# A change to a kernel

A Trainium2 kernel in raw Bass. Each change is traced through the code before it is run; then its result is given, and at the end why.

## The inputs

From the reference program:

~~~python
D_MODEL = 1024
BATCH = 1
SEQ = 512
DEPTH = 2
CHUNK = 128
RET_HEADS = 4
RET_QK_DIM = 128
RET_V_DIM = 256
RET_QK_WIDTH = RET_HEADS * RET_QK_DIM
RET_V_WIDTH = RET_HEADS * RET_V_DIM
GMLP_GROUPS = 4
GMLP_WIDTH = D_MODEL
GMLP_GROUP_DIM = GMLP_WIDTH // GMLP_GROUPS
POOL_WINDOWS = (2, 4, 8, 16)
POOL_GROUPS = 4
POOL_WIDTH = D_MODEL
POOL_GROUP_DIM = POOL_WIDTH // POOL_GROUPS
N_BRANCH = 3
BRANCH_WIDTH = D_MODEL
D_FF = 4 * D_MODEL
N_MOD = 6
ROPE_BASE = 10000.0
EPS = 1e-6
SPLITS = (RET_QK_WIDTH, RET_QK_WIDTH, RET_V_WIDTH, RET_V_WIDTH,
          GMLP_WIDTH, GMLP_WIDTH, POOL_WIDTH, N_BRANCH * D_MODEL)
D_IN = 2 * RET_QK_WIDTH + 2 * RET_V_WIDTH + 2 * GMLP_WIDTH + POOL_WIDTH + N_BRANCH * D_MODEL
N_A_LAYERS = DEPTH // 2
N_B_LAYERS = DEPTH - N_A_LAYERS
A_HEADS = 16
A_HEAD_DIM = D_MODEL // A_HEADS
A_QKV_WIDTH = 3 * A_HEADS * A_HEAD_DIM
Q_BLOCK = 128
B_GROUPS = ((128, 1), (512, 4), (2048, 16))
B_N_GROUPS = len(B_GROUPS)
B_HEADS_PER_GROUP = 8
def setup_inputs(seed=0):
    out = dict(first_inputs(seed))
    for name, value in second_inputs(seed + 1).items():
        if name != "x":
            out[name + "_2"] = value
    return out
def setup_inputs(seed=0):
    import zlib
    import numpy as np
    out = dict(_drawn_inputs(seed))
    spreads = {}
    factors = {'norm1': 4.821,
     'norm2': 3.449,
     'bs_gmlp': 2.72,
     'vnorm_gmlp': 8.0,
     'b_pool': 29.19,
     'kv_norm_g_2': 3.232,
     'ffn_conv_b_2': 2.869}
    for name, (base, spread) in spreads.items():
        noise = np.random.default_rng([zlib.crc32(name.encode()), seed]).standard_normal(out[name].shape)
        drawn = base * np.exp(spread * noise) if base else spread * noise
        out[name] = __import__('jax').numpy.asarray(drawn.astype(out[name].dtype))
    for name, factor in factors.items():
        out[name] = (out[name] * factor).astype(out[name].dtype)
    return out
~~~

## The kernel

This version passes the check below. Parts that the changes do not touch are left out, as marked.

~~~python
from contextlib import ExitStack, contextmanager
import numpy as np
import concourse.bass as bass
from concourse import mybir
F32 = mybir.dt.float32
F32R = mybir.dt.float32r
I32 = mybir.dt.int32
ACT = mybir.ActivationFunctionType
ALU = mybir.AluOpType
AX = mybir.AxisListType
P = 128
S = 512
D = 1024
KT = D // P
TT = S // P
LAYERS = 2
R_HEADS, R_V = 4, 256
A_HEADS = 16
FF2 = 2816
SLABS = (8, 8, 6)
EPS = 1e-6
NEG = -1e30
RING = 4
# ... lines 24 to 26 left out
N_ADA = 6 * D // P
N_FIRST = 16
FIRST_ON_PE = (1,)
FIRST_MOD = (8, 0, None, 9, 10, 2, 11, 3, 12, 4, 13, 5, 14, 6, 15, 7)
FIRST_SHIFT = tuple(n for n, m in enumerate(FIRST_MOD) if m is None)
# ... lines 32 to 35 left out
FFN2_TILES = 2 * sum(SLABS) + 8 * len(SLABS)
TILES = LAYERS * LAYER_TILES + (16 + 8 + 8 + FFN2_TILES) + (12 + 12 + 12 + 4 + FFN2_TILES)
C_ID, C_ONES, C_FOLD, C_CAUSAL, C_EDGE = 0, P, 2 * P, 3 * P, 4 * P
# ... lines 39 to 45 stand in the diff
class Count:
    def __init__(self, start=0):
        self.n, self.off = start, None
    def value(self, back=0):
        return self.n - back if self.off is None else self.off + (self.n - back)
    def next(self, k=1):
        self.n += k
        return self.value()
# ... lines 54 to 61 left out
        for c, _, off, k in saved:
            c.off = i * k if off is None else off + i * k
        yield i
        for c, n, _, k in saved:
# ... lines 66 to 68 left out
def build(nc, stream, first, xT, cvec, pos, consts, decay, tables, vec1, ws, bs, vec2, wf, outT):
    with ExitStack() as ctx:
        def sb(name, shape, dt=F32):
            return ctx.enter_context(nc.sbuf_tensor(name, shape, dt))
        def sem(name):
            return ctx.enter_context(nc.semaphore(name))
# ... lines 75 to 88 left out
        A, B, M = act3[:, 0:KT], act3[:, KT:2 * KT], act3[:, 2 * KT:3 * KT]
        st = sb("st", [P, 4, S])
        with nc.sbuf_tensor("tabR", [P, 4, S], F32R) as tabR:
            pass
        tab = sb("tab", [P, 3072])
        with nc.sbuf_tensor("scrR", [P, 1280], F32R) as scrR:
            pass
        scr = sb("scr", [P, 1280])
        cst = sb("cst", [P, C_ALL])
        v1 = sb("v1", [P, LAYERS * V_ALL])
        v2 = sb("v2", [P, W_ALL])
# ... lines 100 to 102 left out
        cs = sb("cs", [P, 3, 8])
# ... lines 104 to 107 left out
        stat = sb("stat", [P, 16])
        pb = ctx.enter_context(nc.psum_tensor("pb", [P, 8, S], F32))
        dec = tab[:, 0:2048].rearrange("p (h s) -> p h s", h=R_HEADS)
        cosT, sinT = tab[:, 2048:2560], tab[:, 2560:3072]
        dist, tri = tab[:, 2048:3072], tab[:, 2560:3072]
        wsT = scr[:, 0:512].rearrange("p (g t) -> p g t", g=4)
        bsb = scr[:, 512:1024].rearrange("p (g t) -> p g t", g=4)
        ident, fold = cst[:, C_ID:C_ID + P], cst[:, C_FOLD:C_FOLD + 16]
        zT = tab[:, 0:S]
        rows = tab[:, S:2 * S]
# ... lines 118 to 123 stand in the diff
        sT_at = [0, 512, 896, 1152]
        Osq = [yF[:, h * 2 * S:(h + 1) * 2 * S] for h in range(2)]
        r_head = lambda h: yF[:, (4 + h % 2) * S:(5 + h % 2) * S]
# ... lines 127 to 136 left out
        edgeA = st[:, 1]
# ... lines 138 to 209 left out
        r_tok = stat[:, 8:12]
# ... lines 211 to 218 left out
        half_full = sem("half_full")
        token_full = sem("token_full")
        bank_free = sem("bank_free")
# ... lines 222 to 227 stand in the diff
        layer_done = sem("layer_done")
        c_act = sem("c_act")
        r_turned = sem("r_turned")
        c_in = sem("c_in")
        x_in = [sem(f"x_in{n}") for n in range(4)]
# ... lines 233 to 239 stand in the diff
        h_pool = sem("h_pool")
        dec_in = sem("dec_in")
        c_spread = sem("c_spread")
        c_seen = sem("c_seen")
        ws_seen = sem("ws_seen")
        ws_in = sem("ws_in")
        trig_arg = sem("trig_arg")
        trig = sem("trig")
# ... lines 248 to 253 left out
        squared = sem("squared")
        sq_sum = sem("sq_sum")
        rs_ready = sem("rs_ready")
        rs_full = sem("rs_full")
        summed = sem("summed")
        rooted = sem("rooted")
# ... lines 260 to 336 left out
        def _(sp):
            freed = Count()
            def into_ring(n):
                sp.wait_ge(lo_ready, freed.next())
                sp.dma_start(raw[:, n % RING], stream[n]).then_inc(landed[n % RING], 16)
# ... lines 342 to 351 stand in the diff
            into_ring(0)
            into_place(3, 4)
# ... lines 354 to 359 left out
            sp.dma_start(cst[:, C_FOLD:C_EDGE], consts[:, C_FOLD:C_EDGE]).then_inc(fold_in, 16)
            early = 3 * RING
            for n in range(RING, early):
                into_ring(n)
                if n == early - 4:
                    sp.dma_start(tab[:, 0:2048], decay).then_inc(dec_in, 16)
            with repeat(sp, (TILES - early) // RING, {freed: RING}) as i:
                for s in range(RING):
                    sp.wait_ge(lo_ready, freed.next())
                    sp.dma_start(raw[:, s], stream[bass.ds(i * RING + (early + s), 1)].rearrange("a p c -> (a p) c")
                                 ).then_inc(landed[s], 16)
            for half, n, size in OUTS:
                c = HALF[half]
                sp.wait_ge(out_ready, KT * half + n + size)
                sp.dma_start(outT[:, n:n + size, c], act3[:, n:n + size, c]).then_inc(out_done, 16)
            sp.wait_ge(out_done, 16 * len(OUTS))
# ... lines 376 to 382 stand in the diff
                for k in range(1, KT - 2):
                    pool.wait_ge(squared, sq.next())
                    pool.tensor_tensor(A[:, 0], A[:, 0], A[:, k], ALU.add)
                    pool.drain()
                for k, c, full in ((KT - 2, HALF[0], 1), (KT - 2, HALF[1], 0), (KT - 1, HALF[1], 1)):
                    pool.wait_ge(squared, sq.next(2 if k == KT - 2 and not full else 1))
                    pool.tensor_tensor(A[:, 0, c], A[:, 0, c], A[:, k, c], ALU.add)
# ... lines 390 to 392 left out
            def sum_last():
                pool.wait_ge(squared, sq.next())
                for k in range(1, KT - 3):
                    pool.wait_ge(squared, sq.next())
                    pool.tensor_tensor(A[:, 0], A[:, 0], A[:, k], ALU.add)
                    pool.drain()
                for half, c in enumerate(HALF):
                    for k in (KT - 3,) if half else (KT - 3, KT - 2):
                        pool.wait_ge(squared, sq.next(2 if half else 1))
# ... lines 402 to 404 left out
            def sum_all(double=False, split=False):
                for k in range(KT):
                    pool.wait_ge(squared, sq.next(2 if double else 1))
# ... lines 408 to 412 left out
                if split:
                    pool.sem_inc(late_added, 1)
                    pool.wait_ge(late_rounded, lr.next())
                    pool.tensor_tensor(sumL, A[:, 0], sumH.bitcast(F32), ALU.subtract)
                    pool.drain()
                pool.sem_inc(sq_sum, 1)
            sq.next(KT)
            for k in range(POOL_RESTS):
                if k < RING:
                    pool.wait_ge(hi_ready, k + 1)
                    pool.tensor_tensor(lo[:, k], raw[:, k], hi[:, k].bitcast(F32), ALU.subtract)
                    pool.drain().then_inc(lo_ready, 1)
# ... lines 425 to 430 stand in the diff
                pool.dma_start(scr[:, 512:1024], bs[span(l, 1)].to_broadcast([P, 512])).then_inc(ws_in, 16)
                pool.wait_ge(ws_in, vecs.next(32))
                pool.sem_inc(ws_seen, 1)
# ... lines 434 to 450 left out
            pool.wait_ge(layer_done, 1 + LAYERS)
# ... lines 452 to 470 left out
            pool.wait_ge(y_ready, 56 * LAYERS + 8)
# ... lines 472 to 491 left out
            for p in range(B_PAIRS):
                if p >= 2:
                    pool.wait_ge(b_total, p - 1)
                for u in (1, 2):
                    for hp in range(2):
                        pool.wait_ge(bT_exp, 2 * (4 * p + u) + hp + 1)
                        total = summed_B(p, hp)
                        if u == 1:
                            first, second = (yF[:, (2 * n + hp) * S:(2 * n + hp + 1) * S] for n in range(2))
# ... lines 501 to 514 left out
        def _(pe):
# ... lines 516 to 519 left out
            on, ss, rs, squares, rounded = Count(1), Count(), Count(), Count(), Count()
            pe.sem_inc(tile_done, 4)
            pe.sem_inc(o_full, 1)
# ... lines 523 to 568 left out
            def spread_c():
                for k in range(KT):
                    ins = pe.matmul(pb[:, 6 + k // 4, k % 4 * P:(k % 4 + 1) * P], cs[:, 1, k:k + 1].to_broadcast([P, P]),
                                    ident, start=True, stop=True)
# ... lines 573 to 579 left out
            def tiles_N(groups, aH, aL, ada=False):
                with repeat(pe, groups, {tiles: RING + 4 * ada, banks: RING}):
                    for s in range(RING):
                        pe.wait_ge(lo_ready, tiles.next(5 if ada and s == 3 else 1))
                        for t in range(TT):
# ... lines 585 to 592 left out
                            if s == RING - 1 and t < TT - 1:
                                ins.then_inc(token_full, 1)
                        ins.then_inc(tile_done, 1)
# ... lines 596 to 606 stand in the diff
                for j in range(KT):
# ... lines 608 to 632 stand in the diff
                        pe.matmul(pb[:, s], w_of[:, s, k * P:(k + 1) * P], a[:, k],
                                  start=k == 0 and w_of is hi and a is hH, stop=False)
                def rounded_in(k):
# ... lines 636 to 641 left out
                keep_busy(4, RING)
# ... lines 643 to 734 left out
            def half_sums(half):
                pe.wait_ge(sq_sum, ss.next())
                pe.wait_ge(squared, squares.next(2 if half else KT))
# ... lines 738 to 741 left out
                ins.then_inc(summed, 1)
            def half_spread(half):
                pe.wait_ge(rs_ready, rs.next())
# ... lines 745 to 748 left out
                ins.then_inc(rs_full, 1)
# ... lines 750 to 757 left out
            def final_mean(half):
                pe.wait_ge(sq_sum, ss.next())
                for k in (0, KT - 2, KT - 1) if half else (0, KT - 1):
                    if k:
                        pe.wait_ge(squared, squares.next((2 if k == KT - 2 else 1) if half else KT))
                    ins = pe.matmul(pb[:, 4 + half, HALF[0]], meanF.to_broadcast([P, P]), A[:, k, HALF[half]],
                                    start=k == 0, stop=k == KT - 1)
                ins.then_inc(summed, 1)
# ... lines 766 to 800 left out
            def late_sums():
                pe.wait_ge(sq_sum, ss.next())
                squares.next(8)
                column_of(0, A[:, 0], True, True).then_inc(summed, 1)
# ... lines 805 to 808 left out
            def second_of_two():
                column_of(1, B[:, 0], False, True).then_inc(summed, 1)
            def late_mean():
                pe.wait_ge(sq_sum, ss.next())
                squares.next(8)
                pe.matmul(pb[:, 5], meanR[:].to_broadcast([P, P]), sumH, start=True, stop=False)
                pe.matmul(pb[:, 5], meanR[:].to_broadcast([P, P]), sumL, start=False, stop=True).then_inc(summed, 1)
            def late_spread(double=False):
                pe.wait_ge(rs_ready, rs.next())
                for n, r in enumerate((r_tok, r_first)[0:1 + double]):
                    for t in range(TT):
                        ins = pe.matmul(pb[:, 5 + n, t * P:(t + 1) * P], r[:, t:t + 1].to_broadcast([P, P]), ident,
                                        start=True, stop=True)
                ins.then_inc(rs_full, 1)
            def gated_pairs(ada=False):
                with repeat(pe, 4, {tiles: RING + 4 * ada, banks: RING}):
                    for s in range(RING):
                        if s % 2:
# ... lines 827 to 832 stand in the diff
            first_norm()
            for l in range(LAYERS):
# ... lines 835 to 843 left out
                v_tok = act3[:, KT:2 * KT].rearrange("p (j a) s -> p j (a s)", j=TT)
# ... lines 845 to 864 left out
                def square_sum(h):
# ... lines 866 to 869 left out
                    pe.matmul(pb[:, mean_bank(h)], onesR[:].to_broadcast([P, P]), sqL(h), start=False, stop=True
                              ).then_inc(summed, 1)
# ... lines 872 to 1073 left out
            def values_A(p):
                last = p == A_HEADS // 2 - 1
# ... lines 1076 to 1244 left out
        def _(act):
# ... lines 1246 to 1249 left out
            act.sem_inc(bank_free, 4)
# ... lines 1251 to 1267 left out
            def to_st(s, scale=1.0, bias=0.0, func=ACT.Identity, bank=None):
                act.wait_ge(st_free, stf.next())
                b = s if bank is None else bank
                act.activation(st[:, s:s + 1], pb[:, b:b + 1], func, bias=bias, scale=scale).then_inc(bank_free, 1)
            def tiles_T(n, drain, uses_st=True, last=False, peel=False, ada=False, x_steps={}):
# ... lines 1273 to 1302 left out
            sums = Count()
            def square(k):
                act.activation(act3[:, at(k)], x[:, at(k)], ACT.Square).then_inc(squared, 1)
            def root(a=0, b=4):
                act.wait_ge(summed, sums.next())
                act.activation(stat[:, 8 + a:8 + b], pb[:, 4, a:b], ACT.Sqrt, bias=epsc, scale=1.0 / D).then_inc(rooted, 1)
            xa, hs = Count(), Count()
            def to_x_halved(shift, peel=False):
                def square_of(k, c):
                    act.wait_ge(x_added, xa.next())
                    act.activation(A[:, k, c], x[:, k, c], ACT.Square).then_inc(squared, 1)
                def rounded(half, k):
                    c = HALF[half]
                    act.wait_ge(h_scaled, hs.next())
                    act.activation(hH[:, k, c], st[:, k % 4, c], ACT.Identity, bias=shift[:, k:k + 1]).then_inc(h_rounded, 1)
# ... lines 1318 to 1341 left out
            def to_late(dst, gain, double=False, second=None):
                def work(k):
                    act.wait_ge(x_added, xa.next())
                    act.activation(dst[:, k], x[:, k], ACT.Identity, bias=0.0, scale=gain[:, k:k + 1]).then_inc(h_rounded, 1)
                    square(k)
                    if double:
                        act.activation(B[:, k], x[:, k], ACT.Square, scale=v2[:, W_FIN1 + k:W_FIN1 + k + 1]).then_inc(squared, 1)
# ... lines 1349 to 1352 left out
            la = Count()
            def wide_rows():
                tick(0)
                act.wait_ge(late_added, la.next())
                act.activation(sumH, A[:, 0], ACT.Copy).then_inc(late_rounded, 1)
                act.wait_ge(summed, sums.next())
                act.activation(rows, pb[:, 5], ACT.Abs_reciprocal_sqrt, bias=epsc, scale=-2.0)
                act.drain()
                act.activation(root_sq, rows, ACT.Square).then_inc(rooted, 1)
            def late_tiles(work, func=ACT.Sqrt):
                act.activation(cs[:, 2, 0:1], epsc, func)
                tick(0)
                for n in range(KT):
                    done.next()
# ... lines 1367 to 1373 stand in the diff
                if double:
                    act.wait_ge(second_mean, 1)
                    act.activation(r_tok, stat2[:, 4:8], ACT.Sqrt).then_inc(rooted, 1)
                act.wait_ge(rs_full, spreads.next())
                act.activation(rows, pb[:, 5], ACT.Copy).then_inc(r_copied, 1)
            def round_h(shift=None, tick_at=None):
                for k in range(KT):
                    if k == tick_at:
                        tick(0)
# ... lines 1383 to 1388 stand in the diff
                if k % 2 == 0:
# ... lines 1390 to 1399 stand in the diff
                act.activation(hi[:, s], raw[:, s], ACT.Copy).then_inc(hi_ready, 1)
            first_hi(0)
            for k in range(KT):
                act.wait_ge(xr_ready, k + 1)
                act.wait_ge(mod_ready, k + 1)
                scale, shift = geff[:, k:k + 1], mod[:, k:k + 1]
                act.activation(hH[:, k], A[:, k], ACT.Identity, bias=shift, scale=scale).then_inc(h_rounded, 1)
# ... lines 1407 to 1409 left out
                    act.wait_ge(h_pool, k - 3)
                act.activation(st[:, k % 4], A[:, k], ACT.Identity, bias=shift, scale=scale)
# ... lines 1412 to 1421 stand in the diff
                tiles_T(16, drain, ada=ada)
            of, means, oa = Count(1), Count(), Count()
            for l in range(LAYERS):
                def drain_to(first, func):
                    def drain(i, s):
                        act.activation(act3[:, at(i * RING + s + first), :], pb[:, s:s + 1], func
                                       ).then_inc(bank_free, 1)
                    return drain
                def drain_tok(first, func):
                    def drain(i, t):
                        act.activation(act3[:, bass.ds(i + first + 2 * t, 1), :], pb[:, t:t + 1], func
                                       ).then_inc(bank_free, 1)
# ... lines 1434 to 1443 left out
                def root_of(h):
                    act.wait_ge(summed, sums.next())
# ... lines 1446 to 1449 left out
                    act.activation(rr_head(h), r_head(h), ACT.Square).then_inc(rooted, 1)
# ... lines 1451 to 1470 left out
                act.activation(stat[:, 8:12], stat[:, 12:16], ACT.Sqrt).then_inc(rooted, 1)
                tiles_T(8, drain_to(0, ACT.Gelu_apprx_tanh), uses_st=False, ada=True)
                for n in range(KT):
# ... lines 1474 to 1477 left out
                    act.activation(A[:, n], pb[:, s], ACT.Copy).then_inc(bank_free, 1)
# ... lines 1479 to 1498 left out
            def conv_ffn(layer):
                wide_rows()
                first = 0
                for j, n in enumerate(SLABS):
                    def gate(m):
                        s = 2 * m % RING + 1
                        act.wait_ge(conv_done, cv.next())
                        act.activation(A[:, s], A[:, s], ACT.Silu).then_inc(gated, 1)
                    if j:
                        tick(0)
                    for i in range(2 * n):
# ... lines 1510 to 1519 left out
                        act.activation(A[:, s], st[:, s], ACT.Identity, scale=w, bias=b).then_inc(c_ready, 1)
                        if i % 2 == 0 and m:
                            act.wait_ge(product, pr.next())
                            act.activation(midH[:, m - 1], A[:, 2 * (m - 1) % RING], ACT.Copy).then_inc(product_hi, 1)
# ... lines 1524 to 1529 left out
            def split_hi(first):
                for n in range(8):
# ... lines 1532 to 1536 left out
                    act.activation(halved[:, first + n], st[:, s], ACT.Copy).then_inc(qk_hi, 1)
# ... lines 1538 to 1545 left out
            act.activation(lf[:, 3], lf[:, 2], ACT.Ln, bias=1.0).then_inc(e_ready, 1)
            split_hi(8)
            act.activation(cs[:, 2, 0:1], epsc, ACT.Exp)
            for g in range(2):
                for s in range(RING):
                    tick(s)
                if g:
                    act.wait_ge(max_full, 1)
                    for a in (0, 64):
                        act.activation(mRow[a:a + 16], pb[0:16, 7], ACT.Copy, scale=-1.0).then_inc(max_row, 1)
# ... lines 1556 to 1564 left out
            def exps_A(p):
                for n, (j, hp) in enumerate(A_BLOCKS):
# ... lines 1567 to 1570 left out
                    act.activation(probsA(p, hp, j), pb[:, a_bank(p, hp, j), a_col(j):a_col(j) + S - j * P], ACT.Exp,
                                   bias=negc[:, h:h + 1]).then_inc(sT_exp, 1)
# ... lines 1573 to 1593 left out
            def max_rows():
                act.wait_ge(b_max, 1)
                for a in (0, 64):
                    act.activation(cRow[a:a + 8], pb[0:8, 6], ACT.Copy, scale=-1.0).then_inc(b_max_row, 1)
                    act.activation(mRow[a:a + 8].rearrange("p (r b) -> p r b", r=4), by_residue(pb[0:8, 6]), ACT.Copy,
                                   scale=-1.0).then_inc(b_max_row, 1)
# ... lines 1600 to 1664 left out
            def final_square(k, c):
                act.wait_ge(x_added, xa.next())
                act.activation(A[:, k, c], x[:, k, c], ACT.Square).then_inc(squared, 1)
            def final_root(half):
                c = HALF[half]
                act.wait_ge(summed, sums.next())
                act.activation(root_y[:, 0, c], pb[:, 4 + half, HALF[0]], ACT.Abs_reciprocal_sqrt, bias=epsc, scale=-2.0)
                act.drain()
                act.activation(root_y[:, 1, c], root_y[:, 0, c], ACT.Square).then_inc(rooted, 1)
            act.activation(cs[:, 2, 0:1], epsc, ACT.Abs_reciprocal_sqrt)
# ... lines 1675 to 1679 left out
            for half, c in enumerate(HALF):
# ... lines 1681 to 1684 left out
        def _(dve):
            split, drained = Count(), Count(4)
            land = [Count() for _ in range(RING)]
# ... lines 1688 to 1693 stand in the diff
            def ada_sum(s, m):
                w = raw[:, s].rearrange("p (a e) -> p a e", a=2)
                dve.tensor_tensor_reduce(w, w, c_all, 1.0, 0.0, ALU.mult, ALU.add, m).then_inc(lo_ready, 1)
            four = stat[:, 0:4]
# ... lines 1698 to 1713 left out
            rf = Count()
# ... lines 1715 to 1765 left out
            roots = Count()
            def newton(bank, y, v, t, scale):
                dve.wait_ge(rooted, roots.next())
# ... lines 1769 to 1825 left out
            def rstd():
                newton(pb[:, 4, 0:4], stat[:, 8:12], stat[:, 12:16], stat[:, 4:8], 1.0 / D)
                dve.sem_inc(rs_ready, 1)
            def add_halved(gate, gain, shift, peel=False):
# ... lines 1830 to 1832 left out
                def rstd_of(half):
                    a, b = 2 * half, 2 * half + 2
                    newton(pb[:, 4, a:b], stat[:, 8 + a:8 + b], stat[:, 12 + a:12 + b], stat[:, 4 + a:4 + b], 1.0 / D)
                    dve.sem_inc(rs_ready, 1)
# ... lines 1837 to 1860 left out
                dve.wait_ge(rs_full, rf.next())
# ... lines 1862 to 1874 left out
                dve.wait_ge(rs_full, rf.next())
# ... lines 1876 to 1884 left out
            def add_to_x(n, last=False, gate=None, final=False, peel=False):
                def add(i, s):
# ... lines 1887 to 1892 left out
                    ins = dve.drain()
                    if final:
# ... lines 1895 to 1933 stand in the diff
            dve.drain()
            dve.wait_ge(c_spread, 1)
            def first_sum(n):
# ... lines 1937 to 1940 left out
                if m < 8:
                    dve.tensor_tensor_reduce(w, w, c_all, 1.0, bias[:, k:k + 1], ALU.mult, ALU.add, mod[:, k:k + 1])
# ... lines 1943 to 1945 left out
            def first_vector(k):
                first_sum(FIRST_MOD.index(8 + k))
                if k in FIRST_ON_PE:
                    dve.wait_ge(shift_full, 1)
                    dve.tensor_tensor(mod[:, k:k + 1], pb[:, SHIFT_BANK[0], 0:1], bias[:, k:k + 1], ALU.add)
                else:
# ... lines 1952 to 1961 stand in the diff
                if k:
                    first_vector(k)
# ... lines 1964 to 1966 left out
            last = KT - 1
            dve.wait_ge(h_pool, 4)
            dve.tensor_scalar(st[:, last % 4], A[:, last], geff[:, last:KT], mod[:, last:KT], ALU.mult, ALU.add)
            for k in range(POOL_RESTS, KT):
                if k < last:
                    dve.wait_ge(h_full, k + 1)
                else:
# ... lines 1974 to 1983 stand in the diff
            dve.tensor_copy(csR[:, 0], cs[:, 1])
            dve.drain()
            dve.tensor_tensor(csR[:, 1], cs[:, 1], csR[:, 0].bitcast(F32), ALU.subtract)
            dve.tensor_tensor(bpps[:], v1[:, V_BP:V_BP + 8], v1[:, V_PS:V_PS + 8], ALU.mult)
            dve.wait_ge(trig, 2)
            dve.tensor_scalar(sinT, sinT, cst[:, C_SIGN:C_SIGN + 1], None, ALU.mult)
            dve.drain()
            sc, mixed = Count(), Count()
            def merge(i, s, first):
                if s % 2 == 0:
                    return
                g, b = st[:, s - 1:s], st[:, s:s + 1]
                n = at(i * 2 + s // 2 + 16)
                if first:
# ... lines 1998 to 2019 left out
            for l in range(LAYERS):
# ... lines 2021 to 2046 left out
                def head_rstd(h):
                    r, rr = r_head(h), rr_head(h)
                    dve.wait_ge(rooted, roots.next())
# ... lines 2050 to 2069 left out
                def y_ret(i, s):
# ... lines 2071 to 2075 left out
                    dve.sem_inc(st_free, 1)
                tiles_T(8, y_ret)
                dve.wait_ge(c_spread, l + 2)
                dve.sem_inc(c_seen, 1)
# ... lines 2080 to 2091 left out
                dve.wait_ge(rooted, roots.next())
# ... lines 2093 to 2100 left out
                for t in range(TT):
                    vt = act3[:, 8 + 2 * t:10 + 2 * t].rearrange("p a s -> p (a s)")
                    dve.tensor_scalar(vt, vt, stat[:, 8 + t:9 + t], None, ALU.mult).then_inc(v_normed, 1)
# ... lines 2104 to 2119 left out
                def pool_tile(n):
                    g, src, cur = n // 2, A[:, n], A[:, n]
                    turns = [scr[:, 0:S], scr[:, S:2 * S]]
# ... lines 2123 to 2145 left out
                for g in range(4):
                    tick(g, width=TILE if g else S)
                    done.next()
                    for e in range(2):
# ... lines 2150 to 2152 left out
                        dve.sem_inc(st_free, 1)
                def last_branch(i, s):
                    if s % 2:
# ... lines 2156 to 2164 left out
                        dve.sem_inc(st_free, 2)
# ... lines 2166 to 2169 left out
                def hidden(i, s):
                        n = at(i * RING + s)
                        u = st[:, s:s + 1]
# ... lines 2173 to 2175 left out
                        dve.sem_inc(st_free, 1)
# ... lines 2177 to 2179 left out
                    tiles_T(8, hidden)
                if l < LAYERS - 1:
                    first_vectors(l + 1)
# ... lines 2183 to 2188 stand in the diff
                    dve.sem_inc(layer_done, 1)
            gt, cr, ph = Count(), Count(), Count()
            def conv_ffn(layer):
                dve.wait_ge(rooted, roots.next())
                dve.scalar_tensor_tensor(root_sq, pb[:, 5], -0.5 * EPS, root_sq, ALU.add, ALU.mult)
# ... lines 2194 to 2196 left out
                first = 0
                for j, n in enumerate(SLABS):
                    def multiplied(m):
                        s = 2 * m % RING
                        dve.wait_ge(gated, gt.next())
                        dve.tensor_tensor(A[:, s], A[:, s], A[:, s + 1], ALU.mult)
                    if j:
                        tick(0)
                    for i in range(2 * n):
# ... lines 2206 to 2208 left out
                        dve.tensor_tensor(st[:, s], pb[:, s], rows, ALU.mult).then_inc(bank_free, 1)
# ... lines 2210 to 2254 left out
            dve.drain().then_inc(rs_ready, 1)
            rf.next()
            hs = Count()
            def tiles_split(scale, hi_at, dst):
# ... lines 2259 to 2261 left out
                for n in range(8):
# ... lines 2263 to 2267 left out
                    dve.scalar_tensor_tensor(st[:, s], pb[:, s], scale, rows, ALU.mult, ALU.mult).then_inc(bank_free, 1)
# ... lines 2269 to 2328 left out
            dve.sem_inc(bank_free, 2)
# ... lines 2330 to 2343 left out
            for n in range(24):
                s, scale = n % RING, 0.125 if n < 12 else 1.0
# ... lines 2346 to 2349 left out
                if n % 12 < 4:
                    dve.scalar_tensor_tensor(act3[:, n], pb[:, s], scale, rows, ALU.mult, ALU.mult).then_inc(bank_free, 1)
# ... lines 2352 to 2377 left out
            def biased(U):
# ... lines 2379 to 2381 left out
                for hp in range(2):
# ... lines 2383 to 2385 left out
                    dve.scalar_tensor_tensor(s, d, cst[:, h:h + 1], s, ALU.mult, ALU.add).then_inc(bT_biased, 1)
            def output(p, part):
# ... lines 2388 to 2393 left out
                else:
# ... lines 2395 to 2397 left out
                    else:
                        dve.drain()
                        dve.wait_ge(y_ready, 56 * LAYERS + 8 + sum(SLABS) + 8 + p)
# ... lines 2401 to 2441 left out
            def final_rstd(half):
                r, rr = root_y[:, 0, HALF[half]], root_y[:, 1, HALF[half]]
                dve.wait_ge(rooted, roots.next())
# ... lines 2445 to 2467 left out
def constants():
    f = np.float32
    c = np.zeros((P, C_ALL), f)
    i, j = np.arange(P)[:, None], np.arange(P)[None]
    c[:, C_ID:C_ID + P] = i == j
    c[:, C_FOLD:C_FOLD + 16] = i % 16 == np.arange(16)[None]
    c[:, C_ONES:C_ONES + P] = 1
    c[:, C_CAUSAL:C_CAUSAL + P] = np.where(j > i, f(NEG), f(0))
    for g in range(4):
        w = 2 ** (g + 1)
        c[:, C_EDGE + 16 * g:C_EDGE + 16 * g + 16] = w / np.minimum(np.arange(1, 17), w)
    half = P // 2
    freq = f(10000.0) ** (-np.arange(half, dtype=f) / f(half))
    c[:, C_FREQ] = np.concatenate([freq, freq])
# ... lines 2482 to 2487 stand in the diff
    decay = np.stack([np.where(rel >= 0, np.exp(lg * np.maximum(rel, 0)), 0) for lg in log_gamma], 1).astype(f)
    t = np.zeros((P, 3 * S), f)
    q, b = np.arange(P)[None] - i, np.arange(256)[None] - P
# ... lines 2491 to 2498 left out
    return c, decay.reshape(P, 2048), t
# ... lines 2500 to 2513 left out
def kernel(**inputs):
# ... lines 2515 to 2542 left out
    wo = tiles_t(a["b_w_out_2"][0])[:, :, 0:512].reshape(4, 2, P, 512).transpose(0, 2, 1, 3).reshape(4, P, TILE)
    parts += [tiles_t(a["b_w_q_2"][0]), tiles_t(wkv[:, 0:1536]), tiles_n(wkv[:, 1536:3072]), wo, *conv_ffn(1)]
    stream = np.concatenate(parts)
    late = iter(tiles_t(a["w_ada"][0][:, 0:D])[list(FIRST_ON_PE)])
    first = np.stack([next(late) if m is None else ada[0][m] for m in FIRST_MOD])
    assert stream.shape == (TILES, P, TILE), stream.shape
    c, decay, tables = constants()
    vec1 = np.concatenate([columns(a[n][l]) for l in range(LAYERS) for n in (
        "norm1", "norm2", "b_ada", "vnorm_gmlp", "b_pool", "pool_scale")], 1)
    bf = np.ascontiguousarray(np.broadcast_to(a["a_b_f_2"][0][None], (P, 16)))
    cw, final = a["ffn_conv_w_2"], columns(a["final_norm"])
    vec2 = np.concatenate([columns(a["kv_norm_g_2"]), columns(a["mix_norm_g_2"]), columns(a["ffn_norm_g_2"]),
                           columns(a["final_norm_g_2"]), final, columns(cw), columns(a["ffn_conv_b_2"]), bf], 1)
    data = {
# ... lines 2557 to 2563 stand in the diff
        "vec2": vec2,
        "wf": np.ascontiguousarray(w[:, 3072:].reshape(KT, P, 16).transpose(1, 0, 2).reshape(P, 128)),
    }
# ... lines 2567 to 2571 left out
    return np.ascontiguousarray(r.results[0]["outT"].transpose(1, 0, 2).reshape(D, S).T)[None]
~~~

## The check

Each version is built for the chip and then run in the instruction-level simulator with its race detector on. The run must end, and the outputs must be finite and agree with the reference within bounds. A version can fail by a data race, a semaphore race, a deadlock, NaN or inf, wrong values, a read of memory that it has not written, or a refusal by the build. The simulator fills memory that was never written with NaN and refuses most reads of bytes that still belong to an earlier tile.

## Change 1, to the kernel above

~~~diff
--- before.py
+++ after.py
@@ -39,7 +39,8 @@
 C_FREQ = C_EDGE + 4 * 16
 C_SIGN, C_EPS, C_HALFPI = C_FREQ + 1, C_FREQ + 2, C_FREQ + 3
 C_SLOPE = C_FREQ + 4
-C_ALL = C_SLOPE + 24
+C_MEAN = C_SLOPE + 24
+C_ALL = C_MEAN + 1
 V_N1, V_N2, V_ADA, V_GAIN, V_BP, V_PS, V_ALL = 0, 8, 16, 64, 72, 80, 88
 W_KV, W_MIX, W_FFN, W_FIN, W_FIN1, W_CW, W_CB, W_BF, W_ALL = 0, 8, 24, 40, 48, 56, 56 + 264, 56 + 352, 56 + 368
 UP = 2 * FF2 // P
@@ -118,6 +119,8 @@
         ones, causal = cst[:, C_ONES:C_ONES + P], cst[:, C_CAUSAL:C_CAUSAL + P]
         edge = cst[:, C_EDGE:C_EDGE + 64].rearrange("p (g t) -> p g t", g=4)
         epsc = cst[:, C_EPS:C_EPS + 1]
+        mean_col, one_row = cst[:, C_MEAN:C_MEAN + 1], cst[0:1, C_SIGN:C_SIGN + 1]
+        first_root, first_rows = tab[:, 0:S], tab[:, S:2 * S]
         Mf = act3[:, 2 * KT:3 * KT].rearrange("p k s -> p (k s)")
         sT = [Mf[:, h * 1280:(h + 1) * 1280] for h in range(2)]
         rT = Mf[:, 2560:3072]
@@ -222,6 +225,9 @@
         st_free = sem("st_free")
         setup_in = sem("setup_in")
         pos_in = sem("pos_in")
+        pos_row = sem("pos_row")
+        pos_spread = sem("pos_spread")
+        fill_ready = sem("fill_ready")
         vec_in = sem("vec_in")
         tab_in = sem("tab_in")
         ws_ready = sem("ws_ready")
@@ -233,7 +239,7 @@
         freq_in = sem("freq_in")
         fold_in = sem("fold_in")
         vec1_in = sem("vec1_in")
-        half_squares = sem("half_squares")
+        pair_squares = sem("pair_squares")
         mod_ready = sem("mod_ready")
         xr_ready = sem("xr_ready")
         h_full = sem("h_full")
@@ -342,10 +348,6 @@
             def into_place(a, b):
                 for m in range(a, b):
                     sp.dma_start(first_at(m), first[m]).then_inc(first_in[m], 16)
-            sp.dma_start(cs[:, 0], cvec).then_inc(c_in, 16)
-            sp.dma_start(scr[:, 0:S].bitcast(I32), pos).then_inc(pos_in, 16)
-            sp.dma_start(cst[:, C_EDGE:C_ALL], consts[:, C_EDGE:C_ALL]).then_inc(freq_in, 16)
-            sp.dma_start(cst[:, 0:C_FOLD], consts[:, 0:C_FOLD]).then_inc(setup_in, 16)
             for n in range(4):
                 sp.dma_start(x[:, 2 * n:2 * n + 2], xT[:, 2 * n:2 * n + 2]).then_inc(x_in[n], 16)
             into_place(0, 3)
@@ -376,7 +378,6 @@
         @block.gpsimd
         def _(pool):
             pool.dma_start(v1[:], vec1).then_inc(vec1_in, 16)
-            pool.dma_start(v2[:], vec2).then_inc(vec_in, 16)
             banks, layers, vecs, sq, osq, osr, lr = Count(4), Count(), Count(), Count(), Count(), Count(), Count()
             def sum_squares():
                 pool.wait_ge(squared, sq.next())
@@ -425,6 +426,7 @@
                 pool.wait_ge(h_full, k + 1)
                 pool.tensor_tensor(hL[:, k], st[:, k % 4], hH[:, k].bitcast(F32), ALU.subtract)
                 pool.drain().then_inc(h_pool, 1)
+            pool.dma_start(v2[:], vec2).then_inc(vec_in, 16)
             for l in range(LAYERS):
                 pool.wait_ge(layer_done, layers.next())
                 pool.dma_start(scr[:, 0:512], ws[span(l, 1)].rearrange("a p c -> (a p) c")).then_inc(ws_in, 16)
@@ -596,11 +598,6 @@
             def keep_busy(n, bank=7):
                 for _ in range(n):
                     pe.matmul(pb[:, bank, 0:P], ident, ones, start=True, stop=True)
-            def column_sums(k, first, last):
-                for t in range(TT):
-                    ins = pe.matmul(pb[:, 4, t:t + 1], A[:, k, t * P:(t + 1) * P], ones[:, 0:1],
-                                    start=first and t == 0, stop=last and t == TT - 1)
-                return ins
             def shift_column(i):
                 n = FIRST_SHIFT[i]
                 pe.wait_ge(first_in[n], 16)
@@ -608,25 +605,27 @@
                     ins = pe.matmul(pb[:, SHIFT_BANK[i], 0:1], first_at(n)[:, j * P:(j + 1) * P], cs[:, 1, j:j + 1],
                                     start=j == 0, stop=j == KT - 1)
                 ins.then_inc(shift_full, 1)
-            def spread_rows():
-                pe.wait_ge(rs_ready, rs.next())
-                for t in range(TT):
-                    ins = pe.matmul(pb[:, 5, t * P:(t + 1) * P], stat[:, 8 + t:9 + t].to_broadcast([P, P]), ident,
-                                    start=True, stop=True)
-                ins.then_inc(rs_full, 1)
+            def warm_up():
+                pe.wait_ge(fill_ready, 1)
+                for _ in range(14):
+                    pe.matmul(pb[:, 1, 0:P], st[:, 0, 0:P], st[:, 0, 0:P], start=True, stop=True)
+            def spread_pos():
+                pe.wait_ge(freq_in, 16)
+                pe.wait_ge(pos_row, 1)
+                pe.matmul(pb[:, 2], one_row.to_broadcast([1, P]), scr[0:1, S:2 * S], start=True, stop=True
+                          ).then_inc(pos_spread, 1)
             def first_norm():
-                keep_busy(15, 1)
-                pe.wait_ge(half_squares, 1)
-                column_sums(0, True, False)
-                keep_busy(6, 1)
-                pe.wait_ge(half_squares, 2)
-                column_sums(4, False, True).then_inc(summed, 1)
+                for k in (0, 1):
+                    pe.wait_ge(squared, k + 1)
+                    pe.matmul(pb[:, 4], mean_col.to_broadcast([P, P]), A[:, k], start=k == 0, stop=False)
+                for n, k in enumerate((2, 4, 6)):
+                    pe.wait_ge(pair_squares, n + 1)
+                    ins = pe.matmul(pb[:, 4], mean_col.to_broadcast([P, P]), A[:, k], start=False, stop=k == 6)
+                ins.then_inc(summed, 1)
                 squares.next(KT)
-                keep_busy(6, 1)
-                spread_rows()
-                keep_busy(2, 1)
+                keep_busy(8, 1)
                 shift_column(0)
-                keep_busy(3, 1)
+                keep_busy(8, 1)
             def first_tiles():
                 def on(k, w_of, a, group):
                     for s in group:
@@ -827,6 +826,8 @@
                             tile_T(s, yH, yL, KT, (y_ready, y_k.value()) if s == 1 else None, ada)
                         else:
                             tile_T(s, hH, hL, ada=ada)
+            warm_up()
+            spread_pos()
             pe.wait_ge(setup_in, 16)
             pe.wait_ge(c_act, 1)
             spread_c()
@@ -1367,7 +1368,7 @@
                     if n + 1 < KT:
                         tick((n + 1) % RING)
                     work(n)
-            spreads = Count(4 * LAYERS - 1)
+            spreads = Count(4 * LAYERS - 2)
             def late_rows(double=False):
                 tick(0)
                 root()
@@ -1383,6 +1384,10 @@
                     act.wait_ge(h_scaled, hs.next())
                     act.activation(hH[:, k], st[:, k % 4], ACT.Identity, bias=0.0 if shift is None else shift[:, k:k + 1]
                                    ).then_inc(h_rounded, 1)
+            act.dma_start(cs[:, 0], cvec).then_inc(c_in, 16)
+            act.dma_start(scr[0:1, 0:S].bitcast(I32), pos).then_inc(pos_in, 16)
+            act.dma_start(cst[:, 0:C_FOLD], consts[:, 0:C_FOLD]).then_inc(setup_in, 16)
+            act.dma_start(cst[:, C_EDGE:C_ALL], consts[:, C_EDGE:C_ALL]).then_inc(freq_in, 16)
             act.wait_ge(c_in, 16)
             act.activation(cs[:, 1], cs[:, 0], ACT.Silu).then_inc(c_act, 1)
             for k in range(KT):
@@ -1390,10 +1395,11 @@
                     act.wait_ge(x_in[k // 2], 16)
                 square(k)
             act.wait_ge(freq_in, 16)
-            act.activation(cs[:, 2, 0:1], epsc, ACT.Sqrt)
-            act.wait_ge(trig_arg, 1)
-            act.activation(cosT, sinT, ACT.Abs)
-            root()
+            act.activation(cs[:, 2, 0:1], epsc, ACT.Abs_reciprocal_sqrt)
+            act.wait_ge(summed, sums.next())
+            act.activation(first_root, pb[:, 4], ACT.Abs_reciprocal_sqrt, bias=epsc, scale=-2.0)
+            act.drain()
+            act.activation(first_rows, first_root, ACT.Square).then_inc(rooted, 1)
             def first_hi(s):
                 split.next()
                 act.wait_ge(landed[s], land[s].next(16))
@@ -1412,10 +1418,12 @@
                 act.drain().then_inc(h_full, 1)
                 if k < RING - 1:
                     first_hi(k + 1)
-                elif k == RING - 1:
-                    act.activation(sinT, sinT, ACT.Sin).then_inc(trig, 1)
-                    act.activation(cosT, cosT, ACT.Sin, scale=-1.0, bias=cst[:, C_HALFPI:C_HALFPI + 1]
-                                   ).then_inc(trig, 1)
+            act.wait_ge(trig_arg, 1)
+            act.activation(cosT, sinT, ACT.Abs)
+            act.drain()
+            act.activation(sinT, sinT, ACT.Sin).then_inc(trig, 1)
+            act.activation(cosT, cosT, ACT.Sin, scale=-1.0, bias=cst[:, C_HALFPI:C_HALFPI + 1]
+                           ).then_inc(trig, 1)
             def pairs(ada=False):
                 def drain(i, s):
                     to_st(s, func=ACT.Identity if s % 2 else ACT.Sigmoid)
@@ -1688,6 +1696,7 @@
             lands = lambda n: {c: 16 * n for c in land}
             done = Count(4)
             ring = {split: RING, drained: RING, done: RING, **lands(1)}
+            dve.memset(st[:, 0, 0:P], 0.0).then_inc(fill_ready, 1)
             dve.sem_inc(lo_ready, 4)
             dve.sem_inc(st_free, 4)
             dve.sem_inc(o_normed, 1)
@@ -1895,39 +1904,33 @@
                         ins.then_inc(x_added, 1)
                 tiles_T(n, add, last=last, peel=peel, from_bank=True)
             dve.sem_inc(mix_free, 2)
-            dve.wait_ge(pos_in, 16)
-            dve.wait_ge(freq_in, 16)
             pi2 = 2 * np.pi
             c1 = 6.28125
             c2 = float(np.float32(round((pi2 - c1) * 2 ** 21) / 2 ** 21))
             c3 = float(np.float32(pi2 - c1 - c2))
             turns_i, turns = scr[:, 0:S].bitcast(I32), scr[:, S:2 * S]
-            dve.tensor_copy(turns, turns_i)
-            dve.drain()
-            dve.tensor_scalar(sinT, turns, cst[:, C_FREQ:C_FREQ + 1], None, ALU.mult)
+            def square_pair(n):
+                dve.wait_ge(squared, n + 2)
+                dve.tensor_tensor(A[:, n], A[:, n], A[:, n + 1], ALU.add)
+                dve.drain().then_inc(pair_squares, 1)
+            def whole_turns_off(c):
+                dve.scalar_tensor_tensor(sinT, turns, -c, sinT, ALU.mult, ALU.add)
+                dve.drain()
+            dve.wait_ge(pos_in, 16)
+            dve.tensor_copy(turns[0:1], turns_i[0:1])
+            dve.drain().then_inc(pos_row, 1)
+            dve.wait_ge(freq_in, 16)
+            dve.wait_ge(pos_spread, 1)
+            dve.tensor_scalar(sinT, pb[:, 2], cst[:, C_FREQ:C_FREQ + 1], None, ALU.mult)
             dve.drain()
             dve.tensor_scalar(turns_i, sinT, 1.0 / pi2, None, ALU.mult)
             dve.drain()
+            square_pair(2)
             dve.tensor_copy(turns, turns_i)
             dve.drain()
-            for c in (c1, c2, c3):
-                dve.scalar_tensor_tensor(sinT, turns, -c, sinT, ALU.mult, ALU.add)
-                dve.drain()
-            dve.tensor_scalar(sinT, sinT, 3.1415925, -3.1415925, ALU.min, ALU.max)
-            dve.drain().then_inc(trig_arg, 1)
-            dve.sem_inc(layer_done, 1)
-            def square_pair(a, b, count):
-                dve.wait_ge(squared, count)
-                dve.tensor_tensor(A[:, a], A[:, a], A[:, b], ALU.add)
-                dve.drain()
-            square_pair(0, 1, 2)
-            square_pair(2, 3, 4)
-            square_pair(0, 2, 4)
-            dve.sem_inc(half_squares, 1)
-            square_pair(4, 5, 6)
-            square_pair(6, 7, 8)
-            square_pair(4, 6, 8)
-            dve.sem_inc(half_squares, 1)
+            square_pair(4)
+            whole_turns_off(c1)
+            square_pair(6)
             gain, bias = v1[:, V_N1:V_N1 + 8], v1[:, V_ADA:V_ADA + 16]
             dve.wait_ge(vec1_in, 16)
             dve.scalar_tensor_tensor(gain2[:], bias[:, 8:16], 1.0, gain, ALU.add, ALU.mult)
@@ -1952,10 +1955,13 @@
                     first_sum(FIRST_MOD.index(k))
                 dve.drain().then_inc(mod_ready, 1)
             first_sum(0)
-            rstd()
             first_sum(1)
             dve.drain().then_inc(mod_ready, 1)
-            dve.wait_ge(rs_full, rf.next())
+            dve.wait_ge(rooted, roots.next())
+            dve.scalar_tensor_tensor(first_rows, pb[:, 4], -0.5 * EPS, first_rows, ALU.add, ALU.mult)
+            dve.drain()
+            dve.scalar_tensor_tensor(pb[:, 5], first_rows, 1.5, first_root, ALU.add, ALU.mult)
+            dve.drain()
             for k in range(KT):
                 dve.tensor_tensor(A[:, k], x[:, k], pb[:, 5], ALU.mult)
                 dve.drain().then_inc(xr_ready, 1)
@@ -1974,10 +1980,14 @@
                     dve.drain()
                     dve.wait_ge(h_rounded, KT)
                 dve.tensor_tensor(hL[:, k], st[:, k % 4], hH[:, k].bitcast(F32), ALU.subtract).then_inc(h_ready, 1)
+            for c in (c2, c3):
+                whole_turns_off(c)
+            dve.tensor_scalar(sinT, sinT, 3.1415925, -3.1415925, ALU.min, ALU.max)
+            dve.drain().then_inc(trig_arg, 1)
+            dve.sem_inc(layer_done, 1)
             dve.wait_ge(setup_in, 16)
             dve.tensor_copy(onesR[:], ones[:, 0:1])
             dve.tensor_scalar(meanR[:], ones[:, 0:1], -0.5 / D, None, ALU.mult)
-            dve.wait_ge(vec_in, 16)
             hr.next(KT)
             dve.tensor_copy(idR[:], ident)
             dve.wait_ge(c_act, 1)
@@ -2183,6 +2193,7 @@
                     add_halved(40, geff, mod[:, 0:8])
                     dve.sem_inc(layer_done, 1)
                 else:
+                    dve.wait_ge(vec_in, 16)
                     dve.tensor_tensor(gain2[:], v2[:, W_FIN1:W_FIN1 + 8], v2[:, W_MIX:W_MIX + 8], ALU.mult)
                     dve.drain().then_inc(gain_ready, 1)
                     late_tiles(lambda k: late_rest(k, hH, hL, gain2), gate=40)
@@ -2482,6 +2493,7 @@
     c[:, C_SIGN] = np.where(np.arange(P) < half, 1, -1)
     c[:, C_EPS] = EPS
     c[:, C_HALFPI] = np.pi / 2
+    c[:, C_MEAN] = -0.5 / D
     c[:, C_SLOPE:C_SLOPE + 24] = np.exp2(-8.0 * np.arange(1, 25) / 24)
     log_gamma = np.log1p(-np.power(2.0, -5.0 - np.arange(R_HEADS)))
     rel = np.arange(S)[None] - i
@@ -2557,7 +2569,7 @@
         "stream": stream, "first": first,
         "xT": np.ascontiguousarray(a["x"][0].T.reshape(KT, P, S).transpose(1, 0, 2)),
         "cvec": columns(a["c"][0]),
-        "pos": np.ascontiguousarray(np.broadcast_to(a["positions"], (P, S))),
+        "pos": np.ascontiguousarray(a["positions"].reshape(1, S)),
         "consts": c, "decay": decay, "tables": tables, "vec1": vec1,
         "ws": np.ascontiguousarray(a["ws_gmlp"].transpose(0, 3, 1, 2).reshape(LAYERS, P, 512)),
         "bs": a["bs_gmlp"].reshape(LAYERS, 512),
~~~

### Trace

1. The hunks, in order.
- `C_MEAN` is added and `C_ALL` grows by one column.
- New views: `mean_col`, `one_row`, `first_root` = tab 0:512, `first_rows` = tab 512:1024.
- Semaphores `pos_row`, `pos_spread`, `fill_ready` are added; `half_squares` becomes `pair_squares`.
- SP loses four loads, which the ACT queue gains; `pos` becomes one row.
- The v2 load moves later on Pool.
- PE: `column_sums` and `spread_rows` go; `warm_up` (bank 1), `spread_pos` (bank 2) and a new `first_norm` (bank 4) come.
- ACT: `spreads` starts at 4*LAYERS-2; the root is wide; the trig work moves behind the h loop.
- DVE: memset of st, new pair sums, Newton into bank 5, range reduction split in two, `layer_done` later, `vec_in` wait moved.
- Host: a mean column and a [1,512] `pos`.

2. Startup on PE. `dve.memset(st[:, 0, 0:P], 0.0).then_inc(fill_ready, 1)` writes what the 14 warm-up matmuls read after `pe.wait_ge(fill_ready, 1)`. ACT later overwrites st[:,0]. Is that ordered behind the PE reads? PE matmuls complete in program order, `pos_spread` follows them, DVE waits for it, and ACT waits for DVE's later `mod_ready`. It is ordered.

3. Positions. ACT loads scr[0:1, 0:512]; DVE waits `pos_in` 16, copies row 0 into scr[0:1, 512:1024], drains and raises `pos_row`. PE waits `freq_in` 16 and `pos_row` 1. The stationary operand is `one_row`, [1,1] broadcast to [1,128], and the moving operand is [1,512]: K=1, M=128, N=512, one bank. `C_SIGN` at partition 0 is 1, since 0 < half. The product puts every position on 128 partitions. DVE reads pb[:,2] after `pos_spread`, as its only PSUM input.

4. Does the later full write of `turns` collide with PE's read of row 0? `tensor_copy(turns, turns_i)` comes after the `pos_spread` wait. The write of all of `turns_i` covers partitions the DMA no longer fills, but nothing reads them before that write. Closed.

5. Is there a startup cycle? PE waits on DVE for `fill_ready` and `pos_row`; before those, DVE waits only for `pos_in`, which an unguarded ACT DMA raises. DVE then waits `pos_spread`, which precedes `setup_in`, `c_act` and `spread_c` on PE. DVE's `c_spread` wait comes after the pair sums. No cycle.

6. Squares. ACT raises `squared` once per k. PE reads A[:,0] at 1 and A[:,1] at 2. DVE's `square_pair(2)` waits 4, `square_pair(4)` waits 6, `square_pair(6)` waits 8; `pair_squares` reaches 1, 2, 3. PE adds A[:,2], A[:,4], A[:,6] at those values. All eight squares are counted once; `start` is true at k=0 only and `stop` at k=6. `mean_col` came under `freq_in`, which PE has already waited for.

7. Arithmetic. Bank 4 holds m' = -0.5*mean. ACT forms y = rsqrt(-2*m' + eps), drains, and writes y². DVE forms (m' - 0.5*eps)*y², drains, adds 1.5 and multiplies by y: one Newton step. It writes fp32 to bank 5, drains, and reads it in the `A[:, k]` loop. Each DVE instruction has at most one PSUM tensor input. DVE's overwrite of A follows `rooted`, which follows `summed`, so PE's reads of A are over.

8. Counts. `summed` and `rooted` keep one increment and one wait each. One `rs_ready` increment goes with its `rs.next()`; one `rs_full` increment goes with DVE's `rf.next()`. ACT's absolute start drops from 7 to 6, matching one fewer earlier `rs_full`. `squares.next(KT)` stays. Balanced.

9. Removing the `rs_ready` wait lets PE run on after `summed`. Can PE write bank 4 while ACT or DVE still reads it? `keep_busy(8, 1)` uses bank 1. `shift_column(0)` uses `SHIFT_BANK[0]`, whose value is left out. `keep_busy(4, RING)` in `first_tiles` writes bank 4, and the six lines before it are left out. The Trainium skill's PSUM page says two engines on one bank and quadrant collide, so the order matters here.

10. If a `h_rounded` wait stands before that `keep_busy`, it is ordered: the first `h_rounded` follows `xr_ready` 1, which follows Newton's last read of bank 4. The use of bank 4, rather than bank 1 as in the calls just before, fits a place where banks 0 to 3 are already accumulating, hence after such a wait. This is an inference. For `SHIFT_BANK[0]`, 4 would put the shift column under those same filler matmuls, whose order against DVE's read is unprinted; 5 would lie under the rows DVE reads and 6 or 7 under the c spread. A bank among 0 to 3 is likelier, and bank 2's reader is ordered by `pair_squares`. No printed line shows a collision, but neither point is fully closed.

11. Bank 2 again: `first_tiles` writes it on data that needs `h_rounded`, after DVE's drained read of the positions. Warm-up and filler in bank 1 are PE's own.

12. tab 0:1024 against the decay load. SP issues it after `into_ring(8)`, whose wait is `lo_ready` 9. DVE gives 4 at the start and tiles 0 to 3 give 5 to 8; the ninth needs the split of tile 4, which on DVE comes after the first norm. So `first_root` and `first_rows` are dead by then. `first_at` is left out, so whether a first tile lies there is not shown.

13. Trig. DVE subtracts c1 early and c2, c3 after the h loop, each followed by a drain; `turns` stays in scr 512:1024. Could Pool overwrite it with `bs`? Pool waits `layer_done` 1, which now comes after the last drain. ACT waits `trig_arg` 1 after its own h loop. Behind its loop over `A[:, k]`, DVE reaches that increment after waits for `h_pool` and `h_rounded`, and neither needs anything that ACT does after its `trig_arg` wait. DVE waits `trig` 2 only later. ACT's `act.drain()` separates Abs from the in-place Sin. No cycle.

14. v2. The wait on `vec_in` now stands before the first printed v2 read, `gain2` in the last layer. ACT's `W_FIN1` scale is read after `x_added` from tiles DVE adds after that wait. The DMA itself waits for nothing that depends on v2.

15. Dropping `rstd()` removes drains between `first_sum(0)` and `first_sum(1)`. The printed consumers sit behind `dve.drain().then_inc(mod_ready, 1)`. The scale branch is partly left out, but the two sums use different first tiles and put their results in different tensors, `geff` and `mod`.

16. Space grows by 4 bytes per partition. ACT may issue DMAs, and `a["positions"].reshape(1, S)` matches the [1,512] destination.

17. Forecast: a pass. The riskiest new access is the wide read of bank 4 once PE no longer waits for `rs_ready`; the order would come from the `h_rounded` wait before `first_tiles` starts its groups, a line not printed. Should it fail, a race on bank 4 would be met first.

Verdict before the run: it passes the check (chance of passing: 77 in 100).

### Result

The version passed the check. It also gave the right result on a Trainium2 chip.

## Why change 1 passed

A near version failed with a data race:

~~~text
RaceCondition: Single-core race (core 0)
READ(scr) without proper synchronization with prior op WRITE(scr) that updates ws_in to 32, but this READ only waited on ws_in >= 0. The prior op is SDMA packets on SWDGE queue 0 (qPoolDynamic) engines 0,1,2,3,4,5,6,7,8,9,10,11,12,13,14,15 (#3 on engine 0).
Prior Instruction I-199 :  PL DMACopy out=[dt.float32@scr_set+512:[[1280, 128], [1, 512]]] in=[dt.float32@bs_set:[[0, 128], [1, 512]]] queue=qPoolDynamic mode=Copy oob_is_err=True cce_op=AluOpType.bypass single_packet=False ant_dge_precooked=False  update:S[ws_in]+=16
[cut]
~~~

From that version to this one:

~~~diff
--- before.py
+++ after.py
@@ -1932,5 +1932,4 @@
             whole_turns_off(c1)
             square_pair(6)
-            dve.sem_inc(layer_done, 1)
             gain, bias = v1[:, V_N1:V_N1 + 8], v1[:, V_ADA:V_ADA + 16]
             dve.wait_ge(vec1_in, 16)
@@ -1986,4 +1985,5 @@
             dve.tensor_scalar(sinT, sinT, 3.1415925, -3.1415925, ALU.min, ALU.max)
             dve.drain().then_inc(trig_arg, 1)
+            dve.sem_inc(layer_done, 1)
             dve.wait_ge(setup_in, 16)
             dve.tensor_copy(onesR[:], ones[:, 0:1])
~~~

The range reduction is now split: `whole_turns_off(c1)` runs before the first norm, and c2 and c3 only after the h loop. Until then `turns`, which is `scr[:, S:2 * S]`, stays live. Pool's `pool.dma_start(scr[:, 512:1024], bs[...])` writes those same columns. Its guard is `pool.wait_ge(layer_done, layers.next())`, so what matters is where DVE raises `layer_done`.

In the passing version `dve.sem_inc(layer_done, 1)` follows `dve.drain().then_inc(trig_arg, 1)`, after both late subtractions have read `turns`. The near version raised it right after `square_pair(6)`, before c2 and c3. Pool could then load `bs` while DVE still had `turns` to read. The message names a READ(scr) against the DMA write of `scr_set+512`, [128, 512], which had taken `ws_in` to 32, with the reader having waited only for `ws_in >= 0`. It does not print the reader; the likely one is the first late `scalar_tensor_tensor` on `turns`.

The rule comes from the code and the message: the release must follow the last read of the columns it gives away. The kernel before change 1 raised `layer_done` after all three subtractions too, so the same order protected it.

The trace in hindsight. The forecast was right. Step 13 decided it: it asked whether Pool could overwrite `turns` with `bs` and closed that with `layer_done` after the last drain, the line the near version moved. Step 17 instead ranked bank 4 riskiest; that rested on an inferred `h_rounded` wait. Steps 9 and 10 rested on left-out lines and a guess at `SHIFT_BANK[0]`; the pass shows no race reported there but does not reveal the bank. Step 12 left open whether a first tile lies in tab 0:1024; the right result speaks against harmful overlap. Step 15's partly unseen scale branch is likewise not contradicted.

To carry over. When part of a computation is moved later in an engine's stream, check that every semaphore increment that hands its scratch columns to another engine's DMA still comes after the last moved read.
